# A change to a kernel

A Trainium2 kernel in Tile for eight cores. Each change is traced through the code before it is run; then its result is given, and at the end why.

## The inputs

From the reference program:

~~~python
D_MODEL = 1024
BATCH = 1
SEQ = 512
DEPTH = 2
N_MEM = 256
N_MIXERS = 2
N_GLA = (DEPTH + 1) // 2
N_CONV = DEPTH // 2
GLA_HEADS = 4
GLA_DK = 128
GLA_DV = 256
GLA_QK = GLA_HEADS * GLA_DK
GLA_V = GLA_HEADS * GLA_DV
GLA_GATE_RANK = 16
GLA_GATE_NORM = 16.0
GLA_CHUNK = 64
CONV_CH = D_MODEL
CONV_WIDTH = 31
MEM_HEADS = 4
MEM_DH = 128
MEM_W = MEM_HEADS * MEM_DH
D_FF = 2816
ALPHA = (2 * DEPTH) ** 0.25
BETA = (8 * DEPTH) ** -0.25
LN_EPS = 1e-5
RMS_EPS = 1e-6
GLA_IN = 2 * GLA_QK + 2 * GLA_V + GLA_GATE_RANK + MEM_W
GLA_OUT_IN = GLA_V + MEM_W
CONV_IN = 2 * CONV_CH + MEM_W
CONV_OUT_IN = CONV_CH + MEM_W
kernel_name = "hybrid_gla_conformer_deepnorm_memory"
_drawn_inputs = setup_float32
def setup_float32(seed: int = 0) -> dict:
    key = jax.random.key(0)
    ks = jax.random.split(key, 20)
    nrm = lambda k, shape, s: jax.random.normal(k, shape, jnp.float32) * s
    return {
        "x": nrm(ks[0], (BATCH, SEQ, D_MODEL), 1.0),
        "mem": nrm(ks[1], (BATCH, N_MEM, D_MODEL), 1.0),
        "ln_g": 1.0 + nrm(ks[2], (DEPTH, 3, D_MODEL), 0.01),
        "ln_b": nrm(ks[3], (DEPTH, 3, D_MODEL), 0.01),
        "ffn1_w_gu": nrm(ks[4], (DEPTH, D_MODEL, 2 * D_FF), D_MODEL ** -0.5),
        "ffn1_w_down": nrm(ks[5], (DEPTH, D_FF, D_MODEL), BETA * D_FF ** -0.5),
        "ffn2_w_gu": nrm(ks[6], (DEPTH, D_MODEL, 2 * D_FF), D_MODEL ** -0.5),
        "ffn2_w_down": nrm(ks[7], (DEPTH, D_FF, D_MODEL), BETA * D_FF ** -0.5),
        "mem_w_kv": nrm(ks[8], (DEPTH, D_MODEL, 2 * MEM_W), D_MODEL ** -0.5),
        "gla_w_in": nrm(ks[9], (N_GLA, D_MODEL, GLA_IN), D_MODEL ** -0.5),
        "gla_w_gate2": nrm(ks[10], (N_GLA, GLA_GATE_RANK, GLA_QK), GLA_GATE_RANK ** -0.5),
        "gla_b_gate": nrm(ks[11], (N_GLA, GLA_QK), 0.01),
        "gla_g_onorm": 1.0 + nrm(ks[12], (N_GLA, GLA_DV), 0.01),
        "gla_w_out": nrm(ks[13], (N_GLA, GLA_OUT_IN, D_MODEL), BETA * GLA_OUT_IN ** -0.5),
        "conv_w_in": nrm(ks[14], (N_CONV, D_MODEL, CONV_IN), D_MODEL ** -0.5),
        "conv_w_dw": nrm(ks[15], (N_CONV, CONV_WIDTH, CONV_CH), CONV_WIDTH ** -0.5),
        "conv_b_dw": nrm(ks[16], (N_CONV, CONV_CH), 0.01),
        "conv_ln_g": 1.0 + nrm(ks[17], (N_CONV, CONV_CH), 0.01),
        "conv_ln_b": nrm(ks[18], (N_CONV, CONV_CH), 0.01),
        "conv_w_out": nrm(ks[19], (N_CONV, CONV_OUT_IN, D_MODEL), BETA * CONV_OUT_IN ** -0.5),
    }
def setup_float32(seed=0):
    import zlib
    import numpy as np
    out = dict(_drawn_inputs(seed))
    spreads = {}
    factors = {'gla_w_gate2': 3.108,
     'gla_b_gate': 24.252,
     'gla_g_onorm': 55.629,
     'conv_b_dw': 8.0,
     'conv_ln_g': 53.668,
     'conv_ln_b': 54.165,
     'mem': 3.328,
     'mem_w_kv': 3.24}
    for name, (base, spread) in spreads.items():
        noise = np.random.default_rng([zlib.crc32(name.encode()), seed]).standard_normal(out[name].shape)
        drawn = base * np.exp(spread * noise) if base else spread * noise
        out[name] = __import__('jax').numpy.asarray(drawn.astype(out[name].dtype))
    for name, factor in factors.items():
        out[name] = (out[name] * factor).astype(out[name].dtype)
    return out
def setup_inputs():
    return {k: jnp.asarray(v).astype(jnp.bfloat16) for k, v in setup_float32(0).items()}
~~~

## The kernel

This version passes the check below. Parts that the changes do not touch are left out, as marked.

~~~python
from concourse import mybir
import concourse.bass as bass
BF = mybir.dt.bfloat16
F32 = mybir.dt.float32
I32 = mybir.dt.int32
ALU = mybir.AluOpType
ACT = mybir.ActivationFunctionType
GROUPS = [list(range(8))]
D = 1024
KC = 8
NH = 2
T = 256
J = 32
FF = 352
FW = (128, 128, 96)
ALPHA = 4.0 ** 0.25
LN_EPS = 1e-5
# ... lines 18 to 23 stand in the diff
        "ffn2_w_down": (None, ALL, None),
        "mem_w_kv": (None, None, ALL),
        "gla_w_gate2": (None, None, ("core_a", "core_b")),
# ... lines 27 to 31 left out
class Kernel:
    def __init__(self, tc, ins, outs):
        self.tc, self.nc, self.ins, self.outs = tc, tc.nc, ins, outs
# ... lines 35 to 50 stand in the diff
        dn = self.wff.tile([128, 3, D], BF, name=f"{name}dn{l}", tag="dn")
        src = ins[f"{name}_w_gu"][l].rearrange("(c p) (two f) -> p c two f", p=128, two=2)
# ... lines 53 to 70 stand in the diff
        w = self.wmix.tile([128, 4, KC, 128], BF, name="gla_in")
        self.load_cols(w[:, 0], src, (pid >> 1) * 128, 128)
        self.load_cols(w[:, 1], src, (pid >> 1) * 128 + 512, 128)
        self.load_cols(w[:, 2], src, pid * 128 + 1024, 128)
        self.load_cols(w[:, 3], src, pid * 128 + 2048, 128)
        self.gla_in = w
    def load_qm(self, l):
        nc, ins = self.nc, self.ins
        src = ins["gla_w_in" if l == 0 else "conv_w_in"][0].rearrange("(c p) n -> p c n", p=128)
# ... lines 80 to 92 stand in the diff
        w = self.setup.tile([128, 2, KC, 128], BF, name="conv_in", tag="m_in")
        self.load_cols(w[:, 0], src, self.pid * 128, 128)
        self.load_cols(w[:, 1], src, self.pid * 128 + 1024, 128)
        self.conv_in = w
# ... lines 97 to 101 left out
        for _ in range(2):
# ... lines 103 to 114 left out
        st = self.bank(f"{name}_st", tag="ln")
# ... lines 116 to 136 left out
    def residual_norm(self, h, ps, l, i):
        nc = self.nc
        name = f"ln{l}{i}{h}"
        z = self.ztmp.tile([128, KC, J], F32, name=f"{name}_z", tag="z")
        nc.vector.scalar_tensor_tensor(out=z[:], in0=self.xo[h], scalar=ALPHA,
                                       in1=ps.rearrange("p (c j) -> p c j", j=J),
                                       op0=ALU.mult, op1=ALU.add)
# ... lines 144 to 171 stand in the diff
            a, b = pss[j][0][0:w], pss[j][1][0:w]
            th = self.hpool.tile([128, T], F32, name=f"{name}_th", tag="th")
            nc.scalar.activation(out=th[0:w], in_=a, func=ACT.Tanh, scale=0.5)
            u = self.hpool.tile([128, T], F32, name=f"{name}_u", tag="u")
            nc.vector.scalar_tensor_tensor(out=u[0:w], in0=th[0:w], scalar=1.0, in1=a,
# ... lines 177 to 201 stand in the diff
                c = 2 * c2 + cc
                for k in range(3):
                    w = FW[k]
                    nc.tensor.matmul(ps[:, cc * T:(cc + 1) * T], lhsT=dn[0:w, k, c * 128:(c + 1) * 128],
                                     rhs=hid[0:w, k], start=k == 0, stop=k == 2)
            dst = ysrc[:, :, 2 * c2:2 * c2 + 2, :]
            src = ps[:].rearrange("p (c s j) -> p s c j", c=2, j=J)
            if c2 % 2 == 0:
# ... lines 210 to 231 stand in the diff
            for c in range(KC):
                nc.tensor.transpose(pt[:, c * 128:(c + 1) * 128], m_in[:, a, c * 128:(c + 1) * 128], self.ident[:])
            nc.vector.tensor_copy(mt[:, :, a * 128:(a + 1) * 128], pt[:].rearrange("p (c t) -> p c t", c=KC))
        own = self.setup.tile([128, 2, 256], BF, name="kv_own", tag="kv_own")
        ps = self.bank("kv_ps")
        for l in range(2):
            for c in range(KC):
# ... lines 239 to 247 stand in the diff
            pt = self.bank(f"v_ps{l}", BF)
            ptv = pt[:].rearrange("p (k h d) -> p k h d", k=2, h=4)
            for k in range(2):
                for hd in range(4):
# ... lines 252 to 257 stand in the diff
        xo = self.xo[h]
        ps = self.bank(f"{name}_q", tag="mm")
        for hd in range(4):
            for c in range(KC):
                nc.tensor.matmul(ps[:, hd * J:(hd + 1) * J], lhsT=wqm[:, c, hd * 128:(hd + 1) * 128], rhs=xo[:, c],
# ... lines 263 to 268 stand in the diff
                             start=True, stop=True, tile_position=(0, hd * J))
        scale = 128 ** -0.5
        mx = self.at.tile([128, 1], F32, name=f"{name}_mx", tag="mamx")
        nc.vector.tensor_reduce(out=mx[:], in_=sc[:, 0:256], axis=mybir.AxisListType.X, op=ALU.max)
        nb = self.at.tile([128, 1], F32, name=f"{name}_nb", tag="manb")
        nc.vector.tensor_scalar(out=nb[:], in0=mx[:], scalar1=-scale, scalar2=None, op0=ALU.mult)
        p = self.at.tile([128, 256], F32, name=f"{name}_p", tag="map")
        sm = self.at.tile([128, 1], F32, name=f"{name}_sm", tag="masm")
        nc.scalar.activation(out=p[:], in_=sc[:, 0:256], func=ACT.Exp, bias=nb[:], scale=scale, accum_out=sm[:])
        rs = self.at.tile([128, 1], F32, name=f"{name}_rs", tag="mars")
# ... lines 279 to 302 stand in the diff
        wat = self.setup.tile([16, D], BF, name="wat", tag="mt")
        nc.vector.tensor_copy(wat[:], pt[0:16, :])
        wg = self.wmix.tile([128, KC, 128], BF, name="wg")
        for s in range(2):
            ps = self.bank(f"wg_ps{s}")
# ... lines 308 to 312 left out
        self.wg = wg
        mask = self.const.tile([128, 128], BF, name="att_mask")
# ... lines 315 to 318 left out
        self.mask = mask
# ... lines 320 to 324 left out
        self.vm = self.const.tile([128, 2, 2, 128], BF, name="vm")
        nc.gpsimd.memset(self.vm[:], 0.0)
        self.state = self.const.tile([128, 128], F32, name="state")
    def gla_mix(self, h):
        nc = self.nc
        xr = self.xr[h]
# ... lines 331 to 360 stand in the diff
        e1 = g.tile([128, T], F32, name=f"{name}_e1", tag="g3")
# ... lines 362 to 374 stand in the diff
        ke = g.tile([128, T], BF, name=f"{name}_ke", tag="gke")
        nc.vector.tensor_tensor(out=ke[:], in0=ps_qk[:, T:2 * T], in1=e2[:], op=ALU.mult)
        kd = g.tile([128, T], BF, name=f"{name}_kd", tag="gkd")
        last = e1[:].rearrange("p (n t) -> p n t", t=64)[:, :, 63:64]
# ... lines 379 to 400 stand in the diff
        for n in range(4):
            if h == 0 and n == 0:
# ... lines 403 to 405 left out
            nc.vector.tensor_copy(s[:], self.state[:])
            sb[n] = s
# ... lines 408 to 413 stand in the diff
                             skip_group_check=True)
            for n in (2 * i, 2 * i + 1):
# ... lines 416 to 436 stand in the diff
        ps = self.bank(f"{name}_ms", tag="ln")
        sqv = sq[:].rearrange("p (hd e) j -> p e hd j", e=2)
        for e in range(2):
            nc.tensor.matmul(ps[:, 0:4 * J], lhsT=self.rms_w[:], rhs=sqv[:, e], start=e == 0, stop=e == 1)
        v = g.tile([128, 4 * J], F32, name=f"{name}_v", tag="ov")
        nc.vector.tensor_scalar(out=v[:], in0=ps[:, 0:4 * J], scalar1=RMS_EPS, scalar2=None, op0=ALU.add)
        y = g.tile([128, 8, J], F32, name=f"{name}_og", tag="oy")
        nc.vector.tensor_tensor(out=y[:], in0=o, in1=gs, op=ALU.mult)
        rs = self.rsqrt_newton(v[:], 4 * J, name)
        rb = rs[:].rearrange("p (hd j) -> p hd j", j=J)
# ... lines 447 to 466 stand in the diff
        name = f"cv{h}"
        w = self.conv_in
        ps = self.bank(f"{name}_ag")
        for s in (1, 0):
# ... lines 471 to 494 stand in the diff
        n2 = self.ztmp.tile([128, KC, J], F32, name=f"{name}_n", tag="z")
        self.layer_norm(got[:], zz, self.cg_half, self.cb_half, n2[:], name)
# ... lines 497 to 502 stand in the diff
        for c in range(KC):
# ... lines 504 to 510 stand in the diff
        src = self.ins["x"][0].rearrange("(a p) d -> p a d", p=128)
        for a in range(4):
# ... lines 513 to 519 stand in the diff
                nc.tensor.transpose(pt[:, c * 128:(c + 1) * 128], self.x_in[:, 2 * h + i, c * 128:(c + 1) * 128],
# ... lines 521 to 531 stand in the diff
        self.xo[h] = xo[:]
    def constants(self):
        nc = self.nc
        from concourse.masks import make_identity
        self.ident = self.const.tile([128, 128], BF, name="ident")
        make_identity(nc, self.ident[:])
        self.quarter = self.const.tile([128, 128], BF, name="quarter")
        nc.vector.tensor_scalar(out=self.quarter[:], in0=self.ident[:], scalar1=0.25, scalar2=None, op0=ALU.mult)
        self.mean_w = self.const.tile([128, 128], BF, name="mean_w")
# ... lines 541 to 557 stand in the diff
        nc.vector.tensor_copy(vec[:], pt[:, 0:128])
        half = self.const.tile([128, 20], F32, name="vec_half")
        nc.vector.tensor_scalar(out=half[:], in0=vec[:, 96:116], scalar1=0.5, scalar2=None, op0=ALU.mult)
# ... lines 561 to 563 left out
        self.cg_half, self.cb_half, self.g_half = half[:, 0:8], half[:, 8:16], half[:, 18:19]
        self.b_gate, self.nb_gate, self.b_dw = vec[:, 112:113], neg[:], vec[:, 113:114]
    def store(self, h):
        nc = self.nc
        out = self.outs[0][0]
        pt = self.bank(f"st_ps{h}", BF, tag="ln")
        for c in range(KC):
# ... lines 571 to 584 stand in the diff
            self.wff = pool("wff", 2)
            self.setup = pool("setup", 1)
            self.small, self.ztmp = pool("small", 4), pool("ztmp", 2)
            self.xpool, self.hpool = pool("xpool", 2), pool("hpool", 2)
            self.ex, self.at, self.gtmp = pool("ex", 2), pool("at", 1), pool("gtmp", 1)
# ... lines 590 to 645 stand in the diff
~~~

## The check

Each version is built for the chip and then run in the instruction-level simulator with its race detector on. The run must end, and the outputs must be finite and agree with the reference within bounds. A version can fail by a data race, a semaphore race, a deadlock, NaN or inf, wrong values, a read of memory that it has not written, or a refusal by the build. The simulator fills memory that was never written with NaN and refuses most reads of bytes that still belong to an earlier tile. Tile gives a tile its slot at its first write; tiles of one tag take their slots in the order in which the code first writes them, while other ready work may be reordered; a deadlock over slots is found when the kernel is built.

## Change 1, to the kernel above

~~~diff
--- before.py
+++ after.py
@@ -18,6 +18,8 @@
 RMS_EPS = 1e-6
 RSQRT_MAGIC = float(0x5F3759DF)
 ALL = ("core_a", "core_b", "hbm")
+IN_FLIGHT = 4
+N_SEMS = 31
 def input_shard_spec():
     return {
         "ffn1_w_down": (None, ALL, None),
@@ -35,16 +37,40 @@
     def bank(self, name, dtype=F32, tag="mm"):
         n = 512 if dtype == F32 else 1024
         return (self.psA if tag == "mm" else self.psB).tile([128, n], dtype, name=name, tag=tag)
-    def exchange(self, dst, src, **pattern):
-        tc = self.tc
-        with tc.collective(replica_groups=GROUPS, shared_outs=[dst], sems=1) as cc:
-            (recv,) = cc.sems
-            inc = cc.remote_dma_broadcast_einops(dst, src, remote_sem=recv, **pattern)
-            cc.wait_inc(recv, inc, acquire=[dst])
+    def open_exchanges(self):
+        xt, ex = self.xt, self.const
+        self.xr_bufs = [[xt.tile([128, 8, KC, J], BF, name=f"xr{h}{k}") for k in range(2)] for h in range(NH)]
+        self.xr_turn = [0] * NH
+        self.yr_bufs = [xt.tile([128, 8, KC * J], BF, name=f"yr{h}") for h in range(NH)]
+        self.gdst = [xt.tile([128, 8, 2, J], BF, name=f"gdst{h}") for h in range(NH)]
+        self.cdst = [xt.tile([128, 8, J], BF, name=f"cdst{h}") for h in range(NH)]
+        self.kv = xt.tile([128, 8, 2, 256], BF, name="kv")
+        outs = [t for p in self.xr_bufs for t in p] + self.yr_bufs + self.gdst + self.cdst + [self.kv]
+        self.ctx = self.tc.collective(replica_groups=GROUPS, shared_outs=[t[:] for t in outs], sems=N_SEMS)
+        self.cc = self.ctx.__enter__()
+        self.sent = 0
+    def next_xr(self, h):
+        self.xr_turn[h] ^= 1
+        return self.xr_bufs[h][self.xr_turn[h]]
+    def send(self, dst, src, **pattern):
+        recv = self.cc.sems[self.sent]
+        inc = self.cc.remote_dma_broadcast_einops(dst, src, remote_sem=recv, **pattern)
+        self.cc.wait_inc(recv, inc, acquire=[dst])
+        if self.sent == 0:
+            self.ctx.__exit__(None, None, None)
+        self.sent += 1
     def allgather(self, dst, src):
-        self.exchange(dst, src, repeat="R p f -> S p R f")
+        self.send(dst, src, repeat="R p f -> S p R f")
     def alltoall(self, dst, src):
-        self.exchange(dst, src, rearrange="R p S f -> S p R f")
+        self.send(dst, src, rearrange="R p S f -> S p R f")
+    def load(self, out, in_):
+        d = self.nc.sync.dma_start(out=out, in_=in_)
+        if len(self.loads) >= IN_FLIGHT:
+            self.tc.add_manual_dep(
+                d.ins, self.loads[-IN_FLIGHT].ins.name,
+                mybir.DependencyInfo(mybir.DependencyClass.Sync, mybir.DependencyReason.DATA), reason="load pacing")
+        self.loads.append(d)
+        return d
     def load_ffn(self, name, l, by_chunk=False):
         nc, ins = self.nc, self.ins
         gu = self.wff.tile([128, KC, 2, FF], BF, name=f"{name}gu{l}", tag="gu")
@@ -53,18 +79,18 @@
         cols = self.pid * FF
         if by_chunk:
             for c in range(KC):
-                nc.sync.dma_start(out=gu[:, c], in_=src[:, c, :, bass.ds(cols, FF)])
+                self.load(out=gu[:, c], in_=src[:, c, :, bass.ds(cols, FF)])
         else:
             for s in range(2):
                 for ab in range(2):
-                    nc.sync.dma_start(out=gu[:, 4 * s:4 * s + 4, ab],
+                    self.load(out=gu[:, 4 * s:4 * s + 4, ab],
                                       in_=src[:, 4 * s:4 * s + 4, ab, bass.ds(cols, FF)])
         wd = ins[f"{name}_w_down"][l]
         for k in range(3):
-            nc.sync.dma_start(out=dn[0:FW[k], k], in_=wd[k * 128:k * 128 + FW[k]])
+            self.load(out=dn[0:FW[k], k], in_=wd[k * 128:k * 128 + FW[k]])
         return gu, dn
     def load_cols(self, tile_ap, src, col, width):
-        self.nc.sync.dma_start(out=tile_ap, in_=src[:, :, bass.ds(col, width)])
+        self.load(out=tile_ap, in_=src[:, :, bass.ds(col, width)])
     def load_gla(self):
         nc, ins, pid = self.nc, self.ins, self.pid
         src = ins["gla_w_in"][0].rearrange("(c p) n -> p c n", p=128)
@@ -80,13 +106,13 @@
         c0 = 3088 if l == 0 else 2048
         w = (self.wmix if l == 0 else self.setup).tile([128, KC, 512], BF, name=f"wqm{l}", tag="wqm0" if l == 0 else "x_in")
         for s in range(2):
-            nc.sync.dma_start(out=w[:, 4 * s:4 * s + 4], in_=src[:, 4 * s:4 * s + 4, c0:c0 + 512])
+            self.load(out=w[:, 4 * s:4 * s + 4], in_=src[:, 4 * s:4 * s + 4, c0:c0 + 512])
         return w
     def load_out(self, l):
         src = self.ins["gla_w_out" if l == 0 else "conv_w_out"][0].rearrange("(k p) d -> p k d", p=128)
         w = self.wout.tile([128, 12, D], BF, name=f"wout{l}", tag="wout")
         for k in (8, 10, 0, 2, 4, 6):
-            self.nc.sync.dma_start(out=w[:, k:k + 2], in_=src[:, k:k + 2])
+            self.load(out=w[:, k:k + 2], in_=src[:, k:k + 2])
         return w
     def load_conv(self):
         src = self.ins["conv_w_in"][0].rearrange("(c p) n -> p c n", p=128)
@@ -144,28 +170,36 @@
         zz = self.ztmp.tile([128, KC, 2, J], BF, name=f"{name}_zz", tag="zz")
         nc.scalar.activation(out=zz[:, :, 1], in_=z[:], func=ACT.Square)
         nc.vector.tensor_copy(zz[:, :, 0], z[:])
+        yield
+        last = (l, i) == (1, 2)
         xb = self.xpool.tile([128, KC, J], BF, name=f"{name}_x", tag=f"xb{h}")
+        if not last:
+            xr = self.next_xr(h)
         k = (l * 3 + i) * KC
         self.layer_norm(z[:], zz, self.vec[:, k:k + KC], self.vec[:, 48 + k:48 + k + KC], xb[:], name)
         self.xo[h] = xb[:]
-        if (l, i) == (1, 2):
-            return self.store(h)
-        xr = self.xpool.tile([128, 8, KC, J], BF, name=f"{name}_xr", tag=f"xr{h}")
-        self.allgather(xr[:].rearrange("p r c j -> p r (c j)"), xb[:].rearrange("p c j -> p (c j)"))
-        self.xr[h] = xr
-    def gate_up(self, h, gu, name, chunk_outer):
-        nc = self.nc
+        if last:
+            self.store(h)
+        else:
+            self.allgather(xr[:].rearrange("p r c j -> p r (c j)"), xb[:].rearrange("p c j -> p (c j)"))
+            self.xr[h] = xr
+        yield
+    def ffn(self, h, weights, l, i, chunk_outer=False):
+        nc = self.nc
+        gu, dn = weights
+        name = f"f{l}{i}{h}"
         xr = self.xr[h]
-        if chunk_outer:
-            pss = [[self.bank(f"{name}_gu{j}{ab}")[:, 0:T] for ab in range(2)] for j in range(3)]
-        else:
-            banks = [self.bank(f"{name}_gu{j}") for j in range(3)]
-            pss = [[p[:, ab * T:(ab + 1) * T] for ab in range(2)] for p in banks]
         hid = self.hpool.tile([128, 3, T], BF, name=f"{name}_h", tag="hid")
+        pss = [[None, None] for _ in range(3)]
+        def bank(j, ab):
+            if chunk_outer:
+                pss[j][ab] = self.bank(f"{name}_gu{j}{ab}")[:, 0:T]
+            elif ab == 0:
+                p = self.bank(f"{name}_gu{j}")
+                pss[j] = [p[:, 0:T], p[:, T:2 * T]]
         def mm(j, ab, c):
             w = FW[j]
-            nc.tensor.matmul(pss[j][ab][0:w],
-                             lhsT=gu[:, c, ab, j * 128:j * 128 + w], rhs=xr[:, :, c, :],
+            nc.tensor.matmul(pss[j][ab][0:w], lhsT=gu[:, c, ab, j * 128:j * 128 + w], rhs=xr[:, :, c, :],
                              start=c == 0, stop=c == KC - 1)
         def act(j):
             w = FW[j]
@@ -177,25 +211,28 @@
                                            op0=ALU.add, op1=ALU.mult)
             nc.vector.tensor_tensor(out=hid[0:w, j], in0=u[0:w], in1=b, op=ALU.mult)
         if chunk_outer:
+            for j in range(3):
+                for ab in range(2):
+                    bank(j, ab)
             for c in range(KC):
                 for j in range(3):
                     for ab in range(2):
                         mm(j, ab, c)
             for j in range(3):
                 act(j)
+            for _ in range(6):
+                yield
         else:
             for j in range(3):
                 for ab in range(2):
+                    bank(j, ab)
                     for c in range(KC):
                         mm(j, ab, c)
-                act(j)
-        return hid
-    def ffn(self, h, weights, l, i, chunk_outer=False):
-        nc = self.nc
-        gu, dn = weights
-        name = f"f{l}{i}{h}"
-        hid = self.gate_up(h, gu, name, chunk_outer)
+                    if ab == 1:
+                        act(j)
+                    yield
         ysrc = self.ex.tile([128, 8, KC, J], BF, name=f"{name}_ys", tag="ysrc")
+        yr = self.yr_bufs[h]
         for c2 in range(4):
             ps = self.bank(f"{name}_y{c2}")
             for cc in range(2):
@@ -210,22 +247,28 @@
                 nc.scalar.copy(out=dst, in_=src)
             else:
                 nc.vector.tensor_copy(dst, src)
-        yr = self.ex.tile([128, 8, KC * J], BF, name=f"{name}_yr", tag="yr")
-        self.alltoall(yr[:], ysrc[:].rearrange("p s c j -> p s (c j)"))
-        return yr
-    def ffn_norm(self, h, yr, l, i):
-        nc = self.nc
+            if c2 == 3:
+                self.alltoall(yr[:], ysrc[:].rearrange("p s c j -> p s (c j)"))
+            yield
+        self.yr[h] = yr
+    def ffn_norm(self, h, l, i):
+        nc = self.nc
+        yr = self.yr[h]
         ps = self.bank(f"fs{l}{i}{h}", tag="ln")
         for r in range(8):
             nc.tensor.matmul(ps[:, 0:KC * J], lhsT=self.quarter[:], rhs=yr[:, r], start=r == 0, stop=r == 7)
-        self.residual_norm(h, ps[:, 0:KC * J], l, i)
-    def mem_kv(self):
-        nc, ins = self.nc, self.ins
+        yield from self.residual_norm(h, ps[:, 0:KC * J], l, i)
+    def load_mem(self):
+        ins = self.ins
         wkv = self.wmix.tile([128, 2, KC, 128], BF, name="wkv")
         for l in range(2):
-            nc.sync.dma_start(out=wkv[:, l], in_=ins["mem_w_kv"][l].rearrange("(c p) n -> p c n", p=128))
+            self.load(out=wkv[:, l], in_=ins["mem_w_kv"][l].rearrange("(c p) n -> p c n", p=128))
         m_in = self.setup.tile([128, 2, D], BF, name="m_in", tag="m_in")
-        nc.sync.dma_start(out=m_in[:], in_=ins["mem"][0].rearrange("(a p) d -> p a d", p=128))
+        self.load(out=m_in[:], in_=ins["mem"][0].rearrange("(a p) d -> p a d", p=128))
+        self.wkv, self.m_in = wkv, m_in
+    def mem_kv(self):
+        nc = self.nc
+        wkv, m_in = self.wkv, self.m_in
         mt = self.setup.tile([128, KC, 256], BF, name="mt", tag="mt")
         for a in range(2):
             pt = self.bank(f"mt_ps{a}", BF)
@@ -239,9 +282,9 @@
                 nc.tensor.matmul(ps[:, l * 256:(l + 1) * 256], lhsT=wkv[:, l, c], rhs=mt[:, c],
                                  start=c == 0, stop=c == KC - 1)
         nc.scalar.copy(out=own[:], in_=ps[:].rearrange("p (l m) -> p l m", l=2))
-        kv = self.wmix.tile([128, 8, 2, 256], BF, name="kv")
+        kv = self.kv
         self.allgather(kv[:].rearrange("p r l m -> p r (l m)"), own[:].rearrange("p l m -> p (l m)"))
-        self.kv = kv
+        yield
         self.v = []
         for l in range(2):
             v = self.wmix.tile([128, 2, 4, 128], BF, name=f"v{l}")
@@ -252,6 +295,7 @@
                     nc.tensor.transpose(ptv[:, k, hd], kv[:, 4 + hd, l, k * 128:(k + 1) * 128], self.ident[:])
             nc.vector.tensor_copy(v[:], ptv)
             self.v.append(v)
+        yield
     def mem_attention(self, h, wqm, l, cat):
         nc = self.nc
         name = f"ma{l}{h}"
@@ -263,6 +307,7 @@
                                  start=c == 0, stop=c == KC - 1)
         q = self.at.tile([128, 4, J], BF, name=f"{name}_qs", tag="maq")
         nc.vector.tensor_copy(q[:], ps[:, 0:128].rearrange("p (h j) -> p h j", h=4))
+        yield
         sc = self.bank(f"{name}_s", tag="mm")
         for hd in range(4):
             nc.tensor.matmul(sc[hd * J:(hd + 1) * J, 0:256], lhsT=q[:, hd], rhs=self.kv[:, hd, l],
@@ -279,24 +324,27 @@
         nc.vector.reciprocal(out=rs[:], in_=sm[:])
         pn = self.at.tile([128, 256], BF, name=f"{name}_pn", tag="mapn")
         nc.vector.tensor_scalar(out=pn[:], in0=p[:], scalar1=rs[:], scalar2=None, op0=ALU.mult)
+        yield
         pt = self.bank(f"{name}_pt", BF, tag="mm")
         for k in range(2):
             nc.tensor.transpose(pt[:, k * 128:(k + 1) * 128], pn[:, k * 128:(k + 1) * 128], self.ident[:])
         pts = self.at.tile([128, 2, 128], BF, name=f"{name}_pts", tag="mapts")
         nc.vector.tensor_copy(pts[:], pt[:, 0:256].rearrange("p (k t) -> p k t", k=2))
+        yield
         o = self.bank(f"{name}_o", tag="mm")
         for hd in range(4):
             for k in range(2):
                 nc.tensor.matmul(o[:, hd * J:(hd + 1) * J], lhsT=self.v[l][:, k, hd],
                                  rhs=pts[:, k, hd * J:(hd + 1) * J], start=k == 0, stop=k == 1)
         nc.vector.tensor_copy(cat[:, 8:12], o[:, 0:128].rearrange("p (h j) -> p h j", h=4))
+        yield
     def gla_prep(self):
         nc, ins = self.nc, self.ins
         src = ins["gla_w_in"][0].rearrange("(c p) n -> p c n", p=128)
         wa = self.setup.tile([128, KC, 16], BF, name="wa", tag="wa")
-        nc.sync.dma_start(out=wa[:], in_=src[:, :, 3072:3088])
+        self.load(out=wa[:], in_=src[:, :, 3072:3088])
         w2 = self.setup.tile([16, 128], BF, name="w2", tag="w2")
-        nc.sync.dma_start(out=w2[:], in_=ins["gla_w_gate2"][0])
+        self.load(out=w2[:], in_=ins["gla_w_gate2"][0])
         pt = self.bank("wa_ps", BF)
         for c in range(KC):
             nc.tensor.transpose(pt[0:16, c * 128:(c + 1) * 128], wa[:, c], self.ident[:])
@@ -331,30 +379,22 @@
         name = f"gla{h}"
         g = self.gtmp
         w = self.gla_in
+        def project(ps, lhs):
+            for c in range(KC):
+                nc.tensor.matmul(ps, lhsT=lhs(c), rhs=xr[:, :, c, :], start=c == 0, stop=c == KC - 1)
         ps_g = self.bank(f"{name}_g")
-        for c in range(KC):
-            nc.tensor.matmul(ps_g[:, 0:T], lhsT=self.wg[:, c], rhs=xr[:, :, c, :], start=c == 0, stop=c == KC - 1)
-        ps_qk = self.bank(f"{name}_qk")
-        for s in range(2):
-            for c in range(KC):
-                nc.tensor.matmul(ps_qk[:, s * T:(s + 1) * T], lhsT=w[:, s, c], rhs=xr[:, :, c, :],
-                                 start=c == 0, stop=c == KC - 1)
-        ps_v = self.bank(f"{name}_v")
-        for c in range(KC):
-            nc.tensor.matmul(ps_v[:, 0:T], lhsT=w[:, 2, c], rhs=xr[:, :, c, :], start=c == 0, stop=c == KC - 1)
-        ps_r = self.bank(f"{name}_r")
-        for c in range(KC):
-            nc.tensor.matmul(ps_r[:, 0:T], lhsT=w[:, 3, c], rhs=xr[:, :, c, :], start=c == 0, stop=c == KC - 1)
+        project(ps_g[:, 0:T], lambda c: self.wg[:, c])
         ab = g.tile([128, T], F32, name=f"{name}_ab", tag="g0")
         nc.scalar.activation(out=ab[:], in_=ps_g[:, 0:T], func=ACT.Abs, bias=self.b_gate)
-        rl = g.tile([128, T], F32, name=f"{name}_rl", tag="g1")
-        nc.scalar.activation(out=rl[:], in_=ps_g[:, 0:T], func=ACT.Relu, bias=self.nb_gate, scale=-1.0)
         em = g.tile([128, T], F32, name=f"{name}_em", tag="g2")
         nc.scalar.activation(out=em[:], in_=ab[:], func=ACT.Exp, scale=-1.0)
         ln = g.tile([128, T], F32, name=f"{name}_ln", tag="g0")
         nc.scalar.activation(out=ln[:], in_=em[:], func=ACT.Ln, bias=1.0)
+        rl = g.tile([128, T], F32, name=f"{name}_rl", tag="g1")
+        nc.vector.tensor_scalar(out=rl[:], in0=ps_g[:, 0:T], scalar1=self.b_gate, scalar2=0.0,
+                                op0=ALU.add, op1=ALU.min)
         nl = g.tile([128, T], F32, name=f"{name}_nl", tag="g2")
-        nc.vector.tensor_tensor(out=nl[:], in0=rl[:], in1=ln[:], op=ALU.add)
+        nc.vector.tensor_tensor(out=nl[:], in0=ln[:], in1=rl[:], op=ALU.subtract)
         cs = g.tile([128, T], F32, name=f"{name}_cs", tag="g1")
         nc.vector.tensor_tensor_scan(out=cs[:], data0=self.keep[:], data1=nl[:], initial=0.0,
                                      op0=ALU.mult, op1=ALU.add)
@@ -362,13 +402,11 @@
         nc.scalar.activation(out=e1[:], in_=cs[:], func=ACT.Exp, scale=-1.0 / 16)
         e2 = g.tile([128, T], F32, name=f"{name}_e2", tag="g4")
         nc.scalar.activation(out=e2[:], in_=cs[:], func=ACT.Exp, scale=1.0 / 16)
-        vt = g.tile([128, T], BF, name=f"{name}_vt", tag="gvt")
-        nc.scalar.copy(out=vt[:], in_=ps_v[:, 0:T])
-        pv = self.bank(f"{name}_pv", BF)
-        for i in range(2):
-            nc.tensor.transpose(pv[:, i * 128:(i + 1) * 128], vt[:, i * 128:(i + 1) * 128], self.ident[:])
-        v = g.tile([128, 2, 128], BF, name=f"{name}_vs", tag="gv")
-        nc.scalar.copy(out=v[:], in_=pv[:, 0:256].rearrange("p (i d) -> p i d", i=2))
+        yield
+        ps_qk = self.bank(f"{name}_qk")
+        project(ps_qk[:, 0:T], lambda c: w[:, 0, c])
+        yield
+        project(ps_qk[:, T:2 * T], lambda c: w[:, 1, c])
         qe = g.tile([128, T], BF, name=f"{name}_qe", tag="gqe")
         nc.vector.scalar_tensor_tensor(out=qe[:], in0=ps_qk[:, 0:T], scalar=128 ** -0.5, in1=e1[:],
                                        op0=ALU.mult, op1=ALU.mult)
@@ -379,22 +417,46 @@
         nc.vector.tensor_tensor(out=kd[:].rearrange("p (n t) -> p n t", t=64),
                                 in0=ke[:].rearrange("p (n t) -> p n t", t=64),
                                 in1=last.to_broadcast([128, T // 64, 64]), op=ALU.mult)
+        yield
+        ps_v = self.bank(f"{name}_v")
+        project(ps_v[:, 0:T], lambda c: w[:, 2, c])
+        vt = g.tile([128, T], BF, name=f"{name}_vt", tag="gvt")
+        nc.vector.tensor_copy(vt[:], ps_v[:, 0:T])
+        yield
+        src = self.ex.tile([128, 8, 2, J], BF, name=f"{name}_src", tag="gsrc")
+        dst = self.gdst[h]
+        ps_r = self.bank(f"{name}_r")
+        project(ps_r[:, 0:T], lambda c: w[:, 3, c])
+        th = g.tile([128, T], F32, name=f"{name}_th", tag="g5")
+        nc.scalar.activation(out=th[:], in_=ps_r[:, 0:T], func=ACT.Tanh, scale=0.5)
+        tg = g.tile([128, T], F32, name=f"{name}_tg", tag="g6")
+        nc.vector.tensor_scalar(out=tg[:], in0=th[:], scalar1=1.0, scalar2=self.g_half, op0=ALU.add, op1=ALU.mult)
+        nc.vector.tensor_tensor(out=src[:, :, 1], in0=tg[:].rearrange("p (s j) -> p s j", j=J),
+                                in1=ps_r[:, 0:T].rearrange("p (s j) -> p s j", j=J), op=ALU.mult)
+        yield
+        pv = self.bank(f"{name}_pv", BF)
+        for i in range(2):
+            nc.tensor.transpose(pv[:, i * 128:(i + 1) * 128], vt[:, i * 128:(i + 1) * 128], self.ident[:])
+        v = g.tile([128, 2, 128], BF, name=f"{name}_vs", tag="gv")
+        nc.vector.tensor_copy(v[:], pv[:, 0:256].rearrange("p (i d) -> p i d", i=2))
+        vm = self.vm
+        for e in range(2):
+            nc.vector.tensor_copy(vm[64 * e:64 * e + 64, :, e], v[64 * e:64 * e + 64])
+        yield
         ps_a = self.bank(f"{name}_a")
         for i in range(2):
             nc.tensor.matmul(ps_a[:, i * 128:(i + 1) * 128], lhsT=ke[:, i * 128:(i + 1) * 128],
                              rhs=qe[:, i * 128:(i + 1) * 128], start=True, stop=True)
-        at = g.tile([128, 2, 128], BF, name=f"{name}_at", tag="gat")
-        nc.vector.tensor_tensor(out=at[:], in0=ps_a[:, 0:256].rearrange("p (i t) -> p i t", i=2),
-                                in1=self.mask[:].unsqueeze(1).to_broadcast([128, 2, 128]), op=ALU.mult)
         pt = self.bank(f"{name}_kt", BF)
         for i in range(2):
             nc.tensor.transpose(pt[:, i * 128:(i + 1) * 128], kd[:, i * 128:(i + 1) * 128], self.ident[:])
         kt = g.tile([128, 2, 128], BF, name=f"{name}_kts", tag="gkt")
         nc.scalar.copy(out=kt[:], in_=pt[:, 0:256].rearrange("p (i d) -> p i d", i=2))
+        at = g.tile([128, 2, 128], BF, name=f"{name}_at", tag="gat")
+        nc.vector.tensor_tensor(out=at[:], in0=ps_a[:, 0:256].rearrange("p (i t) -> p i t", i=2),
+                                in1=self.mask[:].unsqueeze(1).to_broadcast([128, 2, 128]), op=ALU.mult)
+        yield
         ps_u = self.bank(f"{name}_u")
-        vm = self.vm
-        for e in range(2):
-            nc.vector.tensor_copy(vm[64 * e:64 * e + 64, :, e], v[64 * e:64 * e + 64])
         for i in range(2):
             nc.tensor.matmul(ps_u[:, i * 256:(i + 1) * 256], lhsT=kt[:, i], rhs=vm[:, i], start=True, stop=True)
         sb = {}
@@ -408,6 +470,7 @@
             if not (h == 1 and n == 3):
                 nc.vector.scalar_tensor_tensor(out=self.state[:], in0=self.state[:], scalar=e1[:, n * 64 + 63:n * 64 + 64],
                                                in1=ps_u[:, n * 128:(n + 1) * 128], op0=ALU.mult, op1=ALU.add)
+        yield
         ps_o = self.bank(f"{name}_o")
         for i in range(2):
             nc.tensor.matmul(ps_o[:, i * 128:(i + 1) * 128], lhsT=v[:, i], rhs=at[:, i], start=True, stop=False,
@@ -416,21 +479,15 @@
                 if n in sb:
                     nc.tensor.matmul(ps_o[:, n * 64:(n + 1) * 64], lhsT=sb[n][:], rhs=qe[:, n * 64:(n + 1) * 64],
                                      start=False, stop=True, skip_group_check=True)
-        src = self.ex.tile([128, 8, 2, J], BF, name=f"{name}_src", tag="gsrc")
-        th = g.tile([128, T], F32, name=f"{name}_th", tag="g5")
-        nc.scalar.activation(out=th[:], in_=ps_r[:, 0:T], func=ACT.Tanh, scale=0.5)
-        tg = g.tile([128, T], F32, name=f"{name}_tg", tag="g6")
-        nc.scalar.activation(out=tg[:], in_=th[:], func=ACT.Identity, bias=self.g_half, scale=self.g_half)
-        nc.vector.tensor_tensor(out=src[:, :, 1], in0=tg[:].rearrange("p (s j) -> p s j", j=J),
-                                in1=ps_r[:, 0:T].rearrange("p (s j) -> p s j", j=J), op=ALU.mult)
         nc.vector.tensor_copy(src[:, :, 0], ps_o[:, 0:T].rearrange("p (s j) -> p s j", j=J))
-        dst = self.ex.tile([128, 8, 2, J], BF, name=f"{name}_dst", tag="gdst")
         self.alltoall(dst[:].rearrange("p r a j -> p r (a j)"), src[:].rearrange("p s a j -> p s (a j)"))
-        return dst
-    def gla_owner(self, h, got, cat):
+        self.got[h] = dst
+        yield
+    def gla_owner(self, h, cat, wout, l):
         nc = self.nc
         name = f"glo{h}"
         g = self.gtmp
+        got = self.got[h]
         o, gs = got[:, :, 0], got[:, :, 1]
         sq = g.tile([128, 8, J], BF, name=f"{name}_sq", tag="osq")
         nc.scalar.activation(out=sq[:], in_=o, func=ACT.Square)
@@ -447,20 +504,24 @@
         for e in range(2):
             nc.vector.tensor_tensor(out=cat[:, e:8:2], in0=y[:].rearrange("p (hd e) j -> p e hd j", e=2)[:, e],
                                     in1=rb, op=ALU.mult)
+        yield
+        yield from self.out_proj(h, cat, wout, l)
     def conv_prep(self):
         nc, ins = self.nc, self.ins
         wd = self.setup.tile([31, 128], BF, name="wdw", tag="wdw")
-        nc.sync.dma_start(out=wd[:], in_=ins["conv_w_dw"][0])
+        nc.scalar.dma_start(out=wd[:], in_=ins["conv_w_dw"][0])
+        yield
         pt = self.bank("wd_ps", BF)
         nc.tensor.transpose(pt[:, 0:31], wd[:], self.ident[0:31, 0:31])
         wt = self.const.tile([128, 31], F32, name="wdt")
         nc.vector.tensor_scalar(out=wt[:], in0=pt[:, 0:31], scalar1=0.5, scalar2=None, op0=ALU.mult)
         dg = self.wmix.tile([128, 31, 128], BF, name="diag")
         for k in range(31):
-            nc.gpsimd.tensor_scalar(out=dg[:, k], in0=self.ident[:], scalar1=wt[:, k:k + 1], scalar2=None, op0=ALU.mult)
+            nc.vector.tensor_scalar(out=dg[:, k], in0=self.ident[:], scalar1=wt[:, k:k + 1], scalar2=None, op0=ALU.mult)
         self.diag = dg
         self.ubuf = self.const.tile([128, 30 + NH * T], BF, name="ubuf")
         nc.gpsimd.memset(self.ubuf[:, 0:30], 0.0)
+        yield
     def conv_mix(self, h):
         nc = self.nc
         xr = self.xr[h]
@@ -471,24 +532,31 @@
             for c in range(KC):
                 nc.tensor.matmul(ps[:, s * T:(s + 1) * T], lhsT=w[:, s, c], rhs=xr[:, :, c, :],
                                  start=c == 0, stop=c == KC - 1)
-        th = self.gtmp.tile([128, T], F32, name=f"{name}_th", tag="g5")
-        nc.scalar.activation(out=th[:], in_=ps[:, T:2 * T], func=ACT.Tanh, scale=0.5)
+            if s == 1:
+                th = self.gtmp.tile([128, T], F32, name=f"{name}_th", tag="g5")
+                nc.scalar.activation(out=th[:], in_=ps[:, T:2 * T], func=ACT.Tanh, scale=0.5)
+                yield
         u0 = 30 + h * T
         nc.vector.scalar_tensor_tensor(out=self.ubuf[:, u0:u0 + T], in0=th[:], scalar=1.0, in1=ps[:, 0:T],
                                        op0=ALU.add, op1=ALU.mult)
+        yield
+        dst = self.cdst[h]
         po = self.bank(f"{name}_o")
         for k in range(31):
             nc.tensor.matmul(po[:, 0:T], lhsT=self.diag[:, k], rhs=self.ubuf[:, h * T + k:h * T + k + T],
                              start=k == 0, stop=k == 30)
+            if k == 15:
+                yield
         src = self.ex.tile([128, 8, J], BF, name=f"{name}_src", tag="csrc")
         nc.scalar.activation(out=src[:], in_=po[:, 0:T].rearrange("p (s j) -> p s j", j=J), func=ACT.Identity,
                              bias=self.b_dw)
-        dst = self.ex.tile([128, 8, J], BF, name=f"{name}_dst", tag="cdst")
         self.alltoall(dst[:], src[:])
-        return dst
-    def conv_owner(self, h, got, cat):
+        self.got[h] = dst
+        yield
+    def conv_owner(self, h, cat, wout, l):
         nc = self.nc
         name = f"co{h}"
+        got = self.got[h]
         zz = self.ztmp.tile([128, KC, 2, J], BF, name=f"{name}_zz", tag="zz")
         nc.scalar.activation(out=zz[:, :, 1], in_=got[:], func=ACT.Square)
         nc.vector.tensor_copy(zz[:, :, 0], got[:])
@@ -497,6 +565,8 @@
         th = self.ztmp.tile([128, KC, J], F32, name=f"{name}_th", tag="t2")
         nc.scalar.activation(out=th[:], in_=n2[:], func=ACT.Tanh)
         nc.vector.scalar_tensor_tensor(out=cat[:, 0:8], in0=th[:], scalar=1.0, in1=n2[:], op0=ALU.add, op1=ALU.mult)
+        yield
+        yield from self.out_proj(h, cat, wout, l)
     def out_proj(self, h, cat, wout, l):
         nc = self.nc
         ps = self.bank(f"op{l}{h}", tag="ln")
@@ -504,7 +574,9 @@
             for n, k in enumerate((8, 9, 10, 11, 0, 1, 2, 3, 4, 5, 6, 7)):
                 nc.tensor.matmul(ps[:, c * J:(c + 1) * J], lhsT=wout[:, k, c * 128:(c + 1) * 128], rhs=cat[:, k],
                                  start=n == 0, stop=n == 11)
-        self.residual_norm(h, ps[:, 0:KC * J], l, 1)
+            if c == 3:
+                yield
+        yield from self.residual_norm(h, ps[:, 0:KC * J], l, 1)
     def load_x(self):
         nc = self.nc
         self.x_in = self.setup.tile([128, 4, D], BF, name="x_in", tag="x_in")
@@ -513,7 +585,7 @@
             (nc.scalar if a % 2 else nc.sync).dma_start(out=self.x_in[:, a], in_=src[:, a])
     def transpose_x(self, h):
         nc = self.nc
-        xr = self.xpool.tile([128, 8, KC, J], BF, name=f"x0_{h}", tag=f"xr{h}")
+        xr = self.next_xr(h)
         for i in range(2):
             pt = self.bank(f"xt_ps{h}{i}", BF)
             for c in range(KC):
@@ -521,11 +593,8 @@
                                     self.ident[:])
             dst = xr[:, 4 * i:4 * i + 4]
             src = pt[:].rearrange("p (c r j) -> p r c j", c=KC, j=J)
-            for r in range(4):
-                if r % 2 == 0:
-                    nc.vector.tensor_copy(dst[:, r], src[:, r])
-                else:
-                    nc.scalar.copy(out=dst[:, r], in_=src[:, r])
+            nc.vector.tensor_copy(dst[:, 0:2], src[:, 0:2])
+            nc.scalar.copy(out=dst[:, 2:4], in_=src[:, 2:4])
         self.xr[h] = xr
         xo = self.xpool.tile([128, KC, J], BF, name=f"xo0_{h}", tag=f"xb{h}")
         nc.vector.tensor_copy(xo[:].unsqueeze(1), xr[:, bass.ds(self.pid_v, 1)])
@@ -541,17 +610,20 @@
         nc.vector.memset(self.mean_w[:], 1.0 / D)
         self.rms_w = self.const.tile([128, 128], BF, name="rms_w")
         nc.vector.memset(self.rms_w[:], 1.0 / 256)
-    def vectors(self):
+    def load_vectors(self):
         nc, ins = self.nc, self.ins
         rows = self.setup.tile([128, 128], BF, name="rows", tag="rows")
         nc.vector.memset(rows[:], 0.0)
-        nc.sync.dma_start(out=rows[0:48], in_=ins["ln_g"].rearrange("l i (c p) -> (l i c) p", p=128))
-        nc.sync.dma_start(out=rows[48:96], in_=ins["ln_b"].rearrange("l i (c p) -> (l i c) p", p=128))
-        nc.sync.dma_start(out=rows[96:104], in_=ins["conv_ln_g"].rearrange("l (c p) -> (l c) p", p=128))
-        nc.sync.dma_start(out=rows[104:112], in_=ins["conv_ln_b"].rearrange("l (c p) -> (l c) p", p=128))
-        nc.sync.dma_start(out=rows[112:113], in_=ins["gla_b_gate"][:, :])
-        nc.sync.dma_start(out=rows[113:114], in_=ins["conv_b_dw"][:, :])
-        nc.sync.dma_start(out=rows[114:115], in_=ins["gla_g_onorm"][:, :])
+        nc.scalar.dma_start(out=rows[0:48], in_=ins["ln_g"].rearrange("l i (c p) -> (l i c) p", p=128))
+        nc.scalar.dma_start(out=rows[48:96], in_=ins["ln_b"].rearrange("l i (c p) -> (l i c) p", p=128))
+        nc.scalar.dma_start(out=rows[96:104], in_=ins["conv_ln_g"].rearrange("l (c p) -> (l c) p", p=128))
+        nc.scalar.dma_start(out=rows[104:112], in_=ins["conv_ln_b"].rearrange("l (c p) -> (l c) p", p=128))
+        nc.scalar.dma_start(out=rows[112:113], in_=ins["gla_b_gate"][:, :])
+        nc.scalar.dma_start(out=rows[113:114], in_=ins["conv_b_dw"][:, :])
+        nc.scalar.dma_start(out=rows[114:115], in_=ins["gla_g_onorm"][:, :])
+        self.rows = rows
+    def vectors(self):
+        nc, rows = self.nc, self.rows
         pt = self.bank("rows_ps", BF)
         nc.tensor.transpose(pt[:, 0:128], rows[:], self.ident[:])
         vec = self.const.tile([128, 128], F32, name="vec")
@@ -571,14 +643,17 @@
             nc.tensor.transpose(pt[0:J, c * 128:(c + 1) * 128], self.xo[h][:, c], self.ident[:])
         own = self.ex.tile([J, D], BF, name=f"st_own{h}", tag="st_own")
         nc.vector.tensor_copy(own[:], pt[0:J, :])
-        for s in range(2):
-            d0 = s * 512
-            every = self.wff.tile([J, 8, 512], BF, name=f"st_all{h}{s}", tag="gu")
-            self.allgather(every[:], own[:, d0:d0 + 512])
-            nc.sync.dma_start(out=out[h * T:(h + 1) * T, d0:d0 + 512].rearrange("(r j) d -> j r d", j=J), in_=every[:])
+        for s in range(4):
+            d0 = s * 256
+            other = [b[0:J].rearrange("p r c j -> p r (c j)") for b in self.xr_bufs[h]]
+            every = (other[self.xr_turn[h] ^ 1], self.yr_bufs[h][0:J], other[self.xr_turn[h]],
+                     self.kv[0:J].rearrange("p r l m -> p r (l m)")[:, :, h * 256:(h + 1) * 256])[s]
+            self.allgather(every, own[:, d0:d0 + 256])
+            nc.sync.dma_start(out=out[h * T:(h + 1) * T, d0:d0 + 256].rearrange("(r j) d -> j r d", j=J), in_=every)
     def run(self):
         tc, nc = self.tc, self.nc
         from contextlib import ExitStack
+        E = mybir.EngineType
         with ExitStack() as st:
             pool = lambda n, b: st.enter_context(tc.sbuf_pool(name=n, bufs=b))
             self.const, self.wmix, self.wout = pool("const", 1), pool("wmix", 1), pool("wout", 1)
@@ -590,56 +665,88 @@
             self.catp = pool("cat", 2)
             self.psA = st.enter_context(tc.psum_pool(name="psA", bufs=6))
             self.psB = st.enter_context(tc.psum_pool(name="psB", bufs=2))
-            self.xr, self.xo = [None] * NH, [None] * NH
-            self.load_x()
-            self.pid = nc.sync.partition_id()
-            self.pid_v = nc.vector.partition_id()
-            f = self.load_ffn("ffn1", 0, by_chunk=True)
-            self.constants()
-            self.transpose_x(0)
-            self.vectors()
-            for l in range(2):
-                yr = {}
-                if l == 0:
-                    yr[0] = self.ffn(0, f, l, 0, chunk_outer=True)
-                    self.transpose_x(1)
-                    self.mem_kv()
-                    self.load_gla()
-                    self.gla_prep()
-                    wqm = self.load_qm(0)
-                    wout = self.load_out(0)
-                else:
-                    yr[0] = self.ffn(0, f, l, 0)
-                self.ffn_norm(0, yr[0], l, 0)
-                yr[1] = self.ffn(1, f, l, 0)
-                if l == 0:
-                    f2 = self.load_ffn("ffn2", 0)
-                    self.conv_prep()
-                    f3 = self.load_ffn("ffn1", 1)
-                    self.load_conv()
-                    wqm1 = self.load_qm(1)
-                cats = []
-                got = []
-                for h in range(NH):
-                    cat = self.catp.tile([128, 12, J], BF, name=f"cat{l}{h}", tag="cat")
-                    cats.append(cat)
-                    self.mem_attention(h, wqm, l, cat)
-                    got.append(self.gla_mix(h) if l == 0 else self.conv_mix(h))
-                    if h == 0:
-                        self.ffn_norm(1, yr[1], l, 0)
-                for h in range(NH):
-                    (self.gla_owner if l == 0 else self.conv_owner)(h, got[h], cats[h])
-                    self.out_proj(h, cats[h], wout, l)
-                    yr[h] = self.ffn(h, f2, l, 2)
-                    if h == 0 and l == 0:
-                        wout1 = self.load_out(1)
-                        f4 = self.load_ffn("ffn2", 1)
-                for h in range(NH):
-                    self.ffn_norm(h, yr[h], l, 2)
-                    if l == 0:
-                        pass
-                f, f2, wqm = f3, None, wqm1
-                if l == 0:
-                    f2, wout = f4, wout1
+            self.xr, self.xo, self.yr, self.got = [None] * NH, [None] * NH, [None] * NH, [None] * NH
+            self.loads = []
+            self.xt = pool("xt", 1)
+            self.open_exchanges()
+            st.enter_context(tc.manual_schedule(engines={E.PE, E.Pool}))
+            self.emit()
+    def emit(self):
+        nc = self.nc
+        def do(gen, n=1):
+            for _ in range(n):
+                next(gen)
+        def done(gen):
+            for _ in gen:
+                pass
+        def weave(main, side, at):
+            k = 0
+            for _ in main:
+                k += 1
+                do(side, at.get(k, 0))
+        cat = lambda l, h: self.catp.tile([128, 12, J], BF, name=f"cat{l}{h}", tag="cat")
+        SIDE = {3: 1, 5: 1}
+        self.load_x()
+        self.pid = nc.sync.partition_id()
+        self.pid_v = nc.vector.partition_id()
+        f1 = self.load_ffn("ffn1", 0, by_chunk=True)
+        self.constants()
+        self.load_vectors()
+        conv_prep = self.conv_prep()
+        do(conv_prep)
+        self.load_mem()
+        self.load_gla()
+        self.transpose_x(0)
+        self.transpose_x(1)
+        done(self.ffn(0, f1, 0, 0, chunk_outer=True))
+        self.vectors()
+        kv = self.mem_kv()
+        do(kv)
+        self.gla_prep()
+        wqm0 = self.load_qm(0)
+        wout0 = self.load_out(0)
+        f2 = self.load_ffn("ffn2", 0)
+        na = self.ffn_norm(0, 0, 0)
+        weave(self.ffn(1, f1, 0, 0), na, {2: 1, 4: 1})
+        do(kv)
+        self.load_conv()
+        wqm1 = self.load_qm(1)
+        nb = self.ffn_norm(1, 0, 0)
+        ca, cb = cat(0, 0), cat(0, 1)
+        ma, mb = self.mem_attention(0, wqm0, 0, ca), None
+        ga = self.gla_mix(0)
+        do(ma); do(ga); do(ma); do(ga)
+        do(nb); do(ga, 2); do(nb); do(ma); do(ga); do(ma); do(ga)
+        mb = self.mem_attention(1, wqm0, 0, cb)
+        do(mb)
+        done(conv_prep)
+        do(ga); do(mb); do(ga); do(mb); do(ga); do(mb)
+        f3 = self.load_ffn("ffn1", 1)
+        gb = self.gla_mix(1)
+        do(gb, 2)
+        oa = self.gla_owner(0, ca, wout0, 0)
+        do(gb); do(oa); do(gb, 2); do(oa, 2); do(gb); do(oa)
+        do(gb, 3)
+        ob = self.gla_owner(1, cb, wout0, 0)
+        weave(self.ffn(0, f2, 0, 2), ob, {2: 1, 4: 2, 6: 1})
+        wout1 = self.load_out(1)
+        weave(self.ffn(1, f2, 0, 2), self.ffn_norm(0, 0, 2), SIDE)
+        f4 = self.load_ffn("ffn2", 1)
+        weave(self.ffn(0, f3, 1, 0), self.ffn_norm(1, 0, 2), SIDE)
+        weave(self.ffn(1, f3, 1, 0), self.ffn_norm(0, 1, 0), SIDE)
+        nb = self.ffn_norm(1, 1, 0)
+        ca, cb = cat(1, 0), cat(1, 1)
+        ma = self.mem_attention(0, wqm1, 1, ca)
+        va = self.conv_mix(0)
+        do(ma); do(va); do(ma); do(va); do(nb); do(va); do(nb); do(ma); do(va); do(ma)
+        mb = self.mem_attention(1, wqm1, 1, cb)
+        do(mb)
+        vb = self.conv_mix(1)
+        oa = self.conv_owner(0, ca, wout1, 1)
+        do(mb); do(oa); do(mb); do(vb, 2); do(mb); do(oa, 2); do(vb, 2); do(oa)
+        ob = self.conv_owner(1, cb, wout1, 1)
+        weave(self.ffn(0, f4, 1, 2), ob, {1: 1, 3: 2, 5: 1})
+        weave(self.ffn(1, f4, 1, 2), self.ffn_norm(0, 1, 2), SIDE)
+        done(self.ffn_norm(1, 1, 2))
 def kernel(tc, ins, outs):
     Kernel(tc, ins, outs).run()
~~~

### Trace

1. Hunks in order.
- Constants: `IN_FLIGHT = 4`, `N_SEMS = 31`.
- `exchange` goes; `open_exchanges` allocates fixed receive tiles in `xt` and enters one collective, which closes after send 0.
- `load` paces the sync-queue loads.
- `residual_norm`, `ffn`, `ffn_norm`, `mem_kv`, `mem_attention`, `gla_mix`, the owners, `conv_prep`, `conv_mix` and `out_proj` become generators. Receive tiles move to `xr_bufs`, `yr_bufs`, `gdst`, `cdst`, `kv`.
- The gate uses a Vector min; the `diag` build moves to Vector; transposed-x copies merge.
- `store` gathers four 256-column pieces into old receive buffers.
- `run` adds `manual_schedule` for PE and Pool; `emit` interleaves by hand.

2. Semaphores. Each send takes `self.cc.sems[self.sent]`. The sends are 1 kv, 8 FFN alltoalls (4 FFNs by 2 halves), 2 gla, 2 conv, 6 x 2 - 2 = 10 norm allgathers, and 2 x 4 = 8 in the stores. The sum is 31, indices 0 to 30. No semaphore serves two exchanges, so no wait can be met by another exchange's increments.

3. Space. `xt` holds 4 x 4096 + 2 x 4096 + 2 x 1024 + 2 x 512 + 8192 = 35840 bytes per partition. The removed tiles were two xr tags of two slots (16384), yr 8192, gdst 2048, cdst 1024 and kv 8192, also 35840. Growth is nil.

4. Generator counts. A `next` past the end would raise.
- `gla_mix` has 9 yields; `ga` gets 1+1+2+1+1+1+1+1 = 9; `gb` gets 2+1+2+1+3 = 9.
- `mem_attention` has 4; each of its four instances gets 4.
- `gla_owner` has 1 plus 1 at `c == 3` plus 2 = 4; `oa` gets 1+2+1, `ob` 1+2+1.
- `conv_mix` has 4; `va` gets 4, `vb` 2+2. `conv_owner` has 4; `oa` gets 1+2+1.
- Norms have 2, always advanced twice. `ffn` has 6+4 yields, so every weave key is reached.
- `kv` yields twice and is advanced twice.

5. Is any name read before it is set? `self.yr[h] = yr` runs when the weave exhausts its main generator, before the norm starts. `self.got[0]` is set in the ninth step of `ga`, before `oa` begins. `ffn(1, f2...)` takes `self.xr[1]` when first advanced, after `ob`'s fourth step. `vectors()` comes before `gla_prep` and the first norm. `self.v` is filled by the second `do(kv)`, before `ma`. Nothing is missing.

6. Does a peer overwrite data still being read, now that a single handshake opens every buffer? Take `yr_bufs[h]`. Core A's next alltoall into core B needs A's next gathered `xr`, which contains B's norm, which B computed from its read of `yr`. So B's read precedes A's write. For `xr_bufs`, allgather n overwrites the buffer of n-2. A sends n only after receiving the alltoall that follows gather n-1 from B, and B's matmuls on gather n-2 precede that send through data and the fixed PE order. The locally written x in buffer 1 is overwritten by norm (0,1), behind the gla alltoall, hence behind `ffn(h, f1...)` on PE. `gdst` and `cdst` are received once each.

7. The stores. `every` at s=0 is `xr_turn ^ 1`, the (1,0) buffer, last read by `conv_mix`; that is ordered by the conv alltoall. At s=1 it is `yr_bufs[h]`: B may still be reading its last `yr` when A finishes its own norm. What orders this? B's s=0 piece comes from `own`, which depends on B's quarter matmuls, and A does `wait_inc` on s=0 before the s=1 send in program order. Pool is in `manual_schedule`. If sends and waits both sit on Pool, A's s=1 send follows B's read. The engine of `wait_inc` is not printed; the Trainium skill does not say. The order chosen in the tuple, with a drained buffer first, fits that use. At s=2 the buffer was consumed by the last `ffn`, before its alltoall. At s=3 `kv` was last read by `mb`'s score matmuls, ahead of `ffn(0, f4...)` on PE; h selects disjoint 256-column halves.

8. Store shapes: each view is [32, 8, 256], since KC*J = 256 and `kv` flattens to 512 and is cut to 256. Four pieces cover 1024 columns.

9. Gate arithmetic. Old: relu(-(g+b)) + ln. New: `rl` is min(g+b, 0) and `nl = ln - rl`, the same value. The scalar operand `b_gate` is fp32 [128,1], with one tensor input in PSUM. `tg` = (th+1)*g_half equals the old Identity. The second op of `th` in the FFN is unchanged.

10. PSUM. In `conv_mix`, Tanh now reads half T:2T before the s=0 matmuls write the other half of that bank. A start there clears flags, not data, as the Trainium skill's PSUM page says, and Tile serialises two engines on one bank. `ps_qk` is held over a yield, but its first group is complete. FFN pairs in one bank run group after group. `chunk_outer` takes exactly six `mm` slots, all freed by `act`.

11. Slots. Slots. `ztmp` users never overlap in more than two. `at` and `gtmp` have one slot, but `mb` follows the end of `ma`, and `gb` the end of `ga`. In `gtmp`, g1 goes `rl` to `cs` and g2 `em` to `nl`, each after its reader is emitted.

12. Load cycle? Load n depends on load n-4. f3 reuses f1's slot after `ffn(1, f1...)`; f4 reuses f2's after `ffn(1, f2...)`, both emitted earlier; `wout1` follows `ob`; `conv_in` and `wqm1` follow the m_in and x readers. All edges point backwards in program order. Pool order is identical on all cores, and each send needs only earlier work, so cross-core waits close no cycle.

13. Vector `diag` uses SBUF operands with an fp32 pointer, legal. Using `cc` after its exit rests on builder behaviour not shown.

14. Forecast: no certain fault is found. The riskiest access is the s=1 gather into `yr_bufs[h]`, closed by the s=0 `self.cc.wait_inc(recv, inc, acquire=[dst])` under the fixed Pool order, if the wait sits there. The version should pass; a race there is the main alternative.

Verdict before the run: it passes the check (chance of passing: 74 in 100).

### Result

The version failed with a data race.

~~~text
concourse.bass_interp.WorkerRaceCondition: Worker process crashed during simulation: 1 (exit code 1), 2 (exit code 1), 4 (exit code 1), 5 (exit code 1), 6 (exit code 1), 7 (exit code 1)
Worker 1 raised bass_rust.RaceCondition: Multi-core race on yr0_146: prior op issued by core 0, current op issued by core 5 (detected on core 0)
WRITE(yr0_146) without proper synchronization with prior op READ(yr0_146) which is core 0 PE instruction #3098, but this WRITE is only synchronized with core 0 PE instructions through #3038.
Prior Instruction I-2818 :  PE Matmult out=[dt.float32@fs120_2812_set:[[512, 128], [1, 256]]] in=[dt.bfloat16@yr0_146_set+1280:[[2048, 128], [1, 256]], dt.bfloat16@quarter_185_set:[[128, 128], [1, 128]]] start_tensor_calc=False stop_tensor_calc=False tile_size=(128, 128) tile_position=(0, 0) ldweights=False  layer=timed_kernel
Current Instruction I-2897 :  PL RemoteDMABroadcastHostgenTriggerAnt wait:S[DMAHOSTGEN0_88]>=96 out=[dt.bfloat16@yr0_146_set:[[2048, 32], [1, 2048]]] in=[dt.bfloat16@st_own0_2892_set+256:[[1024, 32], [1, 256]]] contiguous_bytes=512 remote_sem=124 remote_sem_name=collective_23_88 local_sem_update=SyncUpdate(sync_type='semaphore', id=132, ant_name='DMAHOSTGEN0_88', update_mode='sem-add-imm', update_value=16, update_reg=None) src_stride_d=0 src_stride_i=262144 src_stride_j=0 dst_stride_s=512 dst_stride_i=262144 dst_stride_j=0 dim_i=32 dim_j=1 dst_shared=False cce=0 cce_dtype=0 replica_group_size= [cut]
Prior Instruction Traceback:
File "kernel.py", line 752, in kernel
Kernel(tc, ins, outs).run()
File "kernel.py", line 673, in run
self.emit()
File "kernel.py", line 749, in emit
weave(self.ffn(1, f4, 1, 2), self.ffn_norm(0, 1, 2), SIDE)
File "kernel.py", line 686, in weave
do(side, at.get(k, 0))
File "kernel.py", line 678, in do
next(gen)
~~~

## Trying a fix

The current line is core 5's Pool send I-2897: it reads `st_own0` at +256, so it is s=1 of `store(0)`, send index 23, as `collective_23_88` shows. It writes `yr0`. The prior line is core 0's PE read I-2818 at +1280, slice r=5 of the `quarter` matmuls in `ffn_norm(0, 1, 2)`. Core 0's s=0 piece follows that read, but `self.cc.wait_inc(recv, inc, acquire=[dst])` executes nothing: it holds accesses to the s=0 buffer, not the s=1 send. The s=1 send reads `own` and writes another buffer, so core 5 is ordered only through PE #3038, short of #3098. The change's tuple entry `self.yr_bufs[h][0:J]` set this off, for both halves. The s=1 send needs the s=0 arrivals. A Pool wait there supplies them; the s=2 and s=3 buffers are already drained. The message is cut at `replica_group_size=`.

~~~diff
--- before.py
+++ after.py
@@ -53,13 +53,13 @@
         self.xr_turn[h] ^= 1
         return self.xr_bufs[h][self.xr_turn[h]]
-    def send(self, dst, src, **pattern):
+    def send(self, dst, src, block=False, **pattern):
         recv = self.cc.sems[self.sent]
         inc = self.cc.remote_dma_broadcast_einops(dst, src, remote_sem=recv, **pattern)
-        self.cc.wait_inc(recv, inc, acquire=[dst])
+        self.cc.wait_inc(recv, inc, acquire=[dst], block_collective=block)
         if self.sent == 0:
             self.ctx.__exit__(None, None, None)
         self.sent += 1
-    def allgather(self, dst, src):
-        self.send(dst, src, repeat="R p f -> S p R f")
+    def allgather(self, dst, src, block=False):
+        self.send(dst, src, block=block, repeat="R p f -> S p R f")
     def alltoall(self, dst, src):
         self.send(dst, src, rearrange="R p S f -> S p R f")
@@ -649,5 +649,5 @@
             every = (other[self.xr_turn[h] ^ 1], self.yr_bufs[h][0:J], other[self.xr_turn[h]],
                      self.kv[0:J].rearrange("p r l m -> p r (l m)")[:, :, h * 256:(h + 1) * 256])[s]
-            self.allgather(every, own[:, d0:d0 + 256])
+            self.allgather(every, own[:, d0:d0 + 256], block=s == 0)
             nc.sync.dma_start(out=out[h * T:(h + 1) * T, d0:d0 + 256].rearrange("(r j) d -> j r d", j=J), in_=every)
     def run(self):
~~~

Each s=1 send now follows a Pool wait for all eight s=0 pieces, each sent after its core's `quarter` matmuls, in both stores. The semaphore total stays 31 and space is unchanged. No wait cycle appears: every core sends s=0 before it waits, and those sends need only earlier work. The remaining risks are a blocking wait declared after the collective's exit, and a hidden race elsewhere; the recount of the other buffers finds none. Chance of passing: 83 in 100.

The patched version passed the check.

The pass confirms that holding the later sends after the s=0 arrivals orders the `yr_bufs[h]` gathers in both stores, and that a blocking wait can be declared after the collective's exit. The patched version was not run on a chip. The patch cures the fault. The Pool wait also holds the s=2 and s=3 sends and, after `store(0)`, the last alltoall. No other printed place needs mending.

## Why change 1 failed

By default `wait_inc` only declares a count, for which later accesses of the buffers in `acquire=` wait; it does not by itself hold the later sends. This rule is a settled tool fact. The earlier kernel used fresh `every` tiles and opened one `tc.collective` per exchange.

No printed line bounds core skew, but core 5 must first run its own norm and store transposes, and no run shows stale data. On a chip no harm is shown, and nothing printed rules it out; in this run only the checker objects.

The trace in hindsight. Step 7 found the right access and closed it wrongly: "If sends and waits both sit on Pool, A's s=1 send follows B's read." The condition was false in the failing version, since `send` passed no `block_collective=True`. The patched version makes it true for s=0.

The test by data dependence that step 6 applied to `yr_bufs` would have shown the gap. A's s=1 piece needs only A's own norm, hence B's alltoall send, and nothing derived from B's read of `yr`.

Step 7 also treated the tuple order as support, which it is not without a wait that holds the next send. Step 14 repeated the false closure. The other recounts hold: 31 sends, 35840 bytes and the yield totals. The s=0, s=2 and s=3 targets are ordered by earlier alltoalls.

To carry over. When separate handshakes give way to reused receive buffers, trace for each remote push an ordering path from the receiver's last read of that buffer to the sender's send, through data, engine order or a wait. A `wait_inc` whose counted pushes follow that read supplies it if the sender's send depends on an access of a buffer in its `acquire=`, or if `block_collective=True` makes it hold the later sends; with neither, as in these stores, it did not.
